# A change to a kernel

A Trainium2 kernel in Tile for eight cores. Each change is traced through the code before it is run; then its result is given, and at the end why.

## The inputs

From the reference program:

~~~python
D_MODEL = 1024
BATCH = 1
SEQ = 2048
DEPTH = 1
D_A = D_MODEL
D_B = D_MODEL
D_MIX = D_A + D_B
N_GROUPS_A = 8
N_HEADS_B = 8
HEAD_DIM_B = D_B // N_HEADS_B
CHUNK = 128
SHORT_CONV = 3
FILTER_EMB = 33
FILTER_HIDDEN = 64
DECAY_TARGET = 1e-2
FAST_DECAY_PCT = 0.3
SLOW_DECAY_PCT = 1.5
D_IN = 4 * D_A + 3 * D_B
EPS = 1e-6
kernel_name = "hyena_gmlp_parallel_hybrid_block"
_drawn_inputs = setup_float32
def setup_float32(seed: int = 0) -> dict:
    key = jax.random.key(0)
    ks = jax.random.split(key, 24)
    n = jax.random.normal
    f32 = jnp.float32
    return {
        "x": n(ks[0], (BATCH, SEQ, D_MODEL), f32),
        "pre_norm_w": 1.0 + 0.05 * n(ks[1], (D_MODEL,), f32),
        "w_in": n(ks[2], (D_MODEL, D_IN), f32) * D_MODEL ** -0.5,
        "conv_w": n(ks[3], (SHORT_CONV, 3 * D_A), f32) * SHORT_CONV ** -0.5,
        "conv_b": 0.01 * n(ks[4], (3 * D_A,), f32),
        "filt_w1": n(ks[5], (FILTER_EMB, FILTER_HIDDEN), f32) * FILTER_EMB ** -0.5,
        "filt_b1": 0.1 * n(ks[6], (FILTER_HIDDEN,), f32),
        "filt_freq1": 1.0 + 0.05 * n(ks[7], (FILTER_HIDDEN,), f32),
        "filt_w2": n(ks[8], (FILTER_HIDDEN, FILTER_HIDDEN), f32) * FILTER_HIDDEN ** -0.5,
        "filt_b2": 0.1 * n(ks[9], (FILTER_HIDDEN,), f32),
        "filt_freq2": 1.0 + 0.05 * n(ks[10], (FILTER_HIDDEN,), f32),
        "filt_w3": n(ks[11], (FILTER_HIDDEN, FILTER_HIDDEN), f32) * FILTER_HIDDEN ** -0.5,
        "filt_b3": 0.1 * n(ks[12], (FILTER_HIDDEN,), f32),
        "filt_freq3": 1.0 + 0.05 * n(ks[13], (FILTER_HIDDEN,), f32),
        "filt_w_out": n(ks[14], (FILTER_HIDDEN, 2 * D_A), f32) * FILTER_HIDDEN ** -0.5,
        "hyena_skip": 0.1 * n(ks[15], (D_A,), f32),
        "sgu_norm_w": 1.0 + 0.05 * n(ks[16], (D_B,), f32),
        "sgu_norm_b": 0.01 * n(ks[17], (D_B,), f32),
        "sgu_w": n(ks[18], (N_HEADS_B, CHUNK, CHUNK), f32) * CHUNK ** -0.5,
        "sgu_b": 1.0 + 0.05 * n(ks[19], (N_HEADS_B, CHUNK), f32),
        "w_out": n(ks[20], (D_MIX, D_MODEL), f32) * D_MIX ** -0.5,
        "post_norm_w": 1.0 + 0.05 * n(ks[21], (D_MODEL,), f32),
    }
def setup_float32(seed=0):
    import zlib
    import numpy as np
    out = dict(_drawn_inputs(seed))
    spreads = {}
    factors = {'conv_b': 59.329,
     'filt_w1': 2.876,
     'filt_b1': 8.0,
     'filt_freq1': 8.0,
     'filt_w2': 2.987,
     'filt_b2': 8.0,
     'filt_freq2': 8.0,
     'filt_w3': 2.784,
     'filt_b3': 8.0,
     'filt_freq3': 34.555,
     'sgu_norm_b': 8.0}
    for name, (base, spread) in spreads.items():
        noise = np.random.default_rng([zlib.crc32(name.encode()), seed]).standard_normal(out[name].shape)
        drawn = base * np.exp(spread * noise) if base else spread * noise
        out[name] = __import__('jax').numpy.asarray(drawn.astype(out[name].dtype))
    for name, factor in factors.items():
        out[name] = (out[name] * factor).astype(out[name].dtype)
    return out
def setup_inputs():
    return {k: jnp.asarray(v).astype(jnp.bfloat16) for k, v in setup_float32(0).items()}
~~~

## The kernel

This version passes the check below. Parts that the changes do not touch are left out, as marked.

~~~python
import math
import ml_dtypes
import numpy as np
from concourse import bass, mybir
from concourse.libnrt import PhysicalAddress, get_dma_mask_from_physical, logical_to_physical_core_id
F32 = mybir.dt.float32
BF = mybir.dt.bfloat16
AF = mybir.ActivationFunctionType
ALU = mybir.AluOpType
ADD, SUB, MUL = ALU.add, ALU.subtract, ALU.mult
L, D = 2048, 1024
EPS = 1e-6
CORES = ("core_a", "core_b", "hbm")
GROUP = [list(range(8))]
MAGIC = 1.5 * 2.0**23
TWO_PI_DOWN = 6.283185
def input_shard_spec():
    return {
        "x": (None, CORES, None),
        "hyena_skip": (CORES,),
        "sgu_norm_w": (CORES,),
        "sgu_norm_b": (CORES,),
        "sgu_w": (CORES, None, None),
        "sgu_b": (CORES, None),
    }
def _tables():
    n = 4096
    k1 = np.arange(256)
    p = np.arange(128)
    ft = np.zeros((128, 8, 2, 512), np.float64)
    gt = np.zeros((128, 8, 4, 256), np.float64)
    n1 = np.arange(256)
    for n2 in range(8):
        for kt in range(2):
            th = 2 * np.pi * np.outer(8 * (kt * 128 + p) + n2, k1 + 0.5) / n
            ft[:, n2, kt, :256] = np.cos(th)
            ft[:, n2, kt, 256:] = -np.sin(th)
            th = 2 * np.pi * np.outer(kt * 128 + p + 0.5, 8 * n1 + n2) / n
            gt[:, n2, kt] = (2 / n) * np.cos(th)
            gt[:, n2, 2 + kt] = -(2 / n) * np.sin(th)
    f32 = np.float32
    bands = 16
    t = np.linspace(0.0, 1.0, L, dtype=f32)[:, None]
    w = (f32(2.0 * math.pi) * np.arange(L, dtype=f32)[:, None] / f32(L)).astype(f32)
    f = np.linspace(1e-4, bands - 1, bands, dtype=f32)[None, :]
    fw = (f * w).astype(f32)
    z = np.concatenate([t, np.cos(fw), -np.sin(fw)], axis=-1).astype(f32)
    z2 = np.zeros((97, 1024), f32)
# ... lines 49 to 74 stand in the diff
    with tc.sbuf_pool(name="sb", bufs=1) as sb, tc.psum_pool(name="psp", bufs=8) as psp:
        def tl(name, shape, dt=BF, tag=None):
            return sb.tile(shape, dt, name=name, tag=tag or name)
        def ps(shape=(128, 512), dt=F32):
            return psp.tile(list(shape), dt, name="ps", tag="ps")
# ... lines 80 to 114 stand in the diff
            def load_w(g, slot=None):
                wg[g] = tl(f"wg{g}", [128, 8, 128], tag=f"wgs{g if slot is None else slot}")
# ... lines 117 to 249 stand in the diff
                ph = ps((128, 2, 2, 128))
                for j in range(2):
                    T.matmul(
                        ph[:, j].rearrange("p d c -> p (d c)"),
                        lhsT=h3[64 * kt : 64 * kt + 64, n2 + j :: 8],
                        rhs=wsd[64 * kt : 64 * kt + 64].rearrange("p d c -> p (d c)"),
# ... lines 256 to 269 stand in the diff
            nc.sync.dma_start(out=sgw[:], in_=ins["sgu_w"][0])
            nbb = tl("nbb", [128, 128])
            nc.sync.dma_start(out=nbb[:], in_=ins["sgu_norm_b"][:].unsqueeze(0).broadcast_to([128, 128]))
# ... lines 273 to 313 stand in the diff
            nc.sync.dma_start(out=woutb[:], in_=wv[:, 8:16])
            post = tl("post", [128, 1024])
            nc.sync.dma_start(out=post[:], in_=ins["post_norm_w"][:].unsqueeze(0).broadcast_to([128, 1024]))
            KV = tl("KV", [128, 2, 2, 8, 2, 128])
            def filt_dft(m):
                for n2 in range(0, 8, 2):
                    pk = ps((128, 2, 2, 128))
                    for j in range(2):
                        for kt in range(2):
                            T.matmul(
                                pk[:, j].rearrange("p d c -> p (d c)"),
                                lhsT=ft[:, n2 + j, kt, m * 128 : m * 128 + 128],
                                rhs=sd[:, kt, n2 + j].rearrange("p d c -> p (d c)"),
                                start=(kt == 0), stop=(kt == 1),
                            )
                    S.copy(KV[:, m // 2, m % 2, n2 : n2 + 2], pk[:])
            R2 = math.sqrt(0.5)
            NP = 24
            STRIPS = ((V, 0, 128 - NP), (P, 128 - NP, 128))
            bft = {}
            for nm, n, tag in (
                ("a", 4, "f1"), ("b", 4, "f2"), ("cx", 4, "bcx"), ("bx", 4, "bbx"), ("cd", 2, "cd"), ("dd", 2, "dd"),
                ("pq", 2, "pq"), ("fg", 2, "fg"), ("fh", 2, "cd"),
            ):
                bft[nm] = (n, tag)
            def dft8(E, lo, hi, A, B, x_t, key, swap=False):
                r, i = (1, 0) if swap else (0, 1)
                w = hi - lo
                pool_s = "" if E is V else "p"
                def tt(o, p, q, op):
                    E.tensor_tensor(o, p, q, op)
                def ten(nm):
                    n, tag = bft[nm]
                    return sb.tile([128, 2, 2, n, w], BF, name=f"{key}{nm}{pool_s}", tag=f"{tag}{pool_s}")
                def at(t, ri, l, n=1):
                    return t[:, ri, :, l : l + n]
                def ab(t, l, n=1):
                    return t[:, :, :, l : l + n].rearrange("p a b n w -> p (a b) n w")
                def xa(ri, l, n=1):
                    return x_t[:, ri, :, l : l + n, lo:hi]
                def xab(l, n=1):
                    return x_t[:, :, :, l : l + n, lo:hi].rearrange("p a b n w -> p (a b) n w")
                aa, bb = ten("a"), ten("b")
                for o, op in ((aa, ADD), (bb, SUB)):
                    for ri in range(2):
                        tt(at(o, ri, 0, 4), A(ri, 0, 4), A(ri, 4, 4), op)
                if B is None:
# ... lines 361 to 367 left out
                cd, dd, pq = ten("cd"), ten("dd"), ten("pq")
# ... lines 369 to 382 left out
                fg, fh = ten("fg"), ten("fh")
# ... lines 384 to 386 left out
                tt(at(fg, i, 1), at(bb, i, 0), at(bx, r, 2), ADD)
                tt(at(fh, r, 0), at(pq, r, 0), at(pq, i, 1), ADD)
                tt(at(fh, i, 0), at(pq, i, 0), at(pq, r, 1), SUB)
                tt(at(fh, r, 1), at(pq, r, 0), at(pq, i, 1), SUB)
                tt(at(fh, i, 1), at(pq, r, 1), at(pq, i, 0), ADD)
                tt(xab(1), ab(fg, 0), ab(fh, 0), ADD)
                tt(xab(5), ab(fg, 0), ab(fh, 0), SUB)
                tt(xab(3), ab(fg, 1), ab(fh, 1), SUB)
                tt(xab(7), ab(fg, 1), ab(fh, 1), ADD)
# ... lines 396 to 398 left out
            for kt in range(2):
                pt = ps((128, 8, 128), BF)
                for n2 in range(8):
                    T.transpose(pt[:, n2], u[:, kt * 1024 + n2 : kt * 1024 + 1024 : 8], ident[:])
                V.tensor_copy(ut[:, kt], pt[:])
            filt_dft(3)
            kx = tl("kx", [128, 2, 2, 8, 128])
            for E, lo, hi in STRIPS:
                dft8(
                    E, lo, hi, lambda ri, l, n: KV[:, ri, :, l : l + n, ri, lo:hi],
                    lambda ri, l, n: KV[:, ri, :, l : l + n, 1 - ri, lo:hi], kx, "kd",
                )
            va = tl("va", [128, 2, 2, 8, 128])
            for m in range(4):
                for nh in range(2):
                    pv = ps((128, 4, 128))
                    for j in range(4):
                        n2 = nh * 4 + j
                        for kt in range(2):
                            T.matmul(
                                pv[:, j], lhsT=ft[:, n2, kt, m * 128 : m * 128 + 128], rhs=ut[:, kt, n2],
                                start=(kt == 0), stop=(kt == 1),
                            )
                    S.copy(va[:, m // 2, m % 2, nh * 4 : nh * 4 + 4], pv[:])
            sdf = sd[:].rearrange("p a b c d -> p (a b c d)")
            S.activation(out=sdf, in_=sdf, func=AF.Abs)
            wouta = tl("wouta", [128, 8, 1024], tag="ft")
            nc.sync.dma_start(out=wouta[:], in_=wv[:, 0:8])
            gt = tl("gt", [128, 8, 4, 256], tag="KV")
            for hh in range(2):
                nc.sync.dma_start(out=gt[:, 4 * hh : 4 * hh + 4], in_=gt_d[:, 4 * hh : 4 * hh + 4])
            ux = tl("ux", [128, 2, 2, 8, 128])
            for E, lo, hi in STRIPS:
                dft8(E, lo, hi, lambda ri, l, n: va[:, ri, :, l : l + n, lo:hi], None, ux, "ud")
            V.tensor_tensor(sd[:, :, :, 0], sd[:, :, :, 0], sd[:, :, :, 1], ALU.max)
            ptw = ps((128, 128), BF)
# ... lines 435 to 468 stand in the diff
            P.tensor_tensor(rs2[:], rs[:], mhalf[:], ALU.pow)
            yx = tl("yx", [128, 2, 2, 8, 128], tag="va")
            for E, lo, hi in STRIPS:
                sfx = "" if E is V else "p"
                w = hi - lo
                mm = [
                    sb.tile([128, 2, 8, w], BF, name=f"m{k}{sfx}", tag=f"{tag}{sfx}")
                    for k, tag in enumerate(("f1", "f2", "bcx", "bbx"))
                ]
                def z(t, ri):
                    return t[:, ri, :, :, lo:hi]
                E.tensor_tensor(mm[0][:], z(ux, 0), z(kx, 0), MUL)
                E.tensor_tensor(mm[1][:], z(ux, 1), z(kx, 1), MUL)
                E.tensor_tensor(z(yx, 0), mm[0][:], mm[1][:], SUB)
# ... lines 483 to 498 stand in the diff
                for j in range(4):
                    T.matmul(pmx[:, j], lhsT=sgv[:, tb * 4 + j], rhs=sgwt[:], start=True, stop=True)
                V.scalar_tensor_tensor(
# ... lines 502 to 512 stand in the diff
            with tc.collective(replica_groups=GROUP, shared_outs=[yb_all[:]], sems=1) as cc:
                for a in range(2):
                    cc.remote_dma_broadcast_einops(
                        yb_all[:, a], yb[:, a * 1024 : a * 1024 + 1024], remote_sem=cc.sems[0],
# ... lines 517 to 597 stand in the diff
                phys = [logical_to_physical_core_id(base + q, arm.node_id_4, trn_type="TRN2") for q in range(8)]
                pa = PhysicalAddress.from_phys(phys[0], node_id=arm.node_id_4)
# ... lines 600 to 609 stand in the diff
~~~

## The check

Each version is built for the chip and then run in the instruction-level simulator with its race detector on. The run must end, and the outputs must be finite and agree with the reference within bounds. A version can fail by a data race, a semaphore race, a deadlock, NaN or inf, wrong values, a read of memory that it has not written, or a refusal by the build. The simulator fills memory that was never written with NaN and refuses most reads of bytes that still belong to an earlier tile. Tile gives a tile its slot at its first write; tiles of one tag take their slots in the order in which the code first writes them, while other ready work may be reordered; a deadlock over slots is found when the kernel is built.

## Change 1, to the kernel above

~~~diff
--- before.py
+++ after.py
@@ -49,26 +49,30 @@
     z2[0:33] = z[:1024].T
     z2[64:97] = z[1024:].T
     deltas = np.abs(np.linspace(math.log(1e-2) / 1.5, math.log(1e-2) / 0.3, D, dtype=f32)).astype(f32)
-    negt = np.zeros((128, 2, 8), f32)
-    for kt in range(2):
-        for n2 in range(8):
-            negt[:, kt, n2] = -t[1024 * kt + 8 * p + n2, 0]
+    t1 = (np.arange(L) / (L - 1)).astype(f32)
+    decl = np.stack([t1[8 * p], np.ones(128, f32)])
+    decr = np.zeros((2, 16, D), f32)
+    for i in range(16):
+        decr[0, i] = -deltas
+        decr[1, i] = -deltas * t1[1024 * (i // 8) + i % 8]
     return (
         ft.astype(ml_dtypes.bfloat16),
         gt.astype(ml_dtypes.bfloat16),
         z2,
-        deltas[None, :],
-        np.concatenate([np.eye(128, dtype=f32), negt.reshape(128, 16)], axis=1),
+        decl,
+        decr,
+        np.eye(128, dtype=f32),
     )
 def kernel(tc, ins, outs):
     nc = tc.nc
     V, S, P, T = nc.vector, nc.scalar, nc.gpsimd, nc.tensor
     out = outs[0]
-    ft_np, gt_np, z2_np, del_np, cst_np = _tables()
+    ft_np, gt_np, z2_np, decl_np, decr_np, cst_np = _tables()
     ft_d = nc.inline_tensor(ft_np, name="ftab")
     gt_d = nc.inline_tensor(gt_np, name="gtab")
     z2_d = nc.inline_tensor(z2_np, name="ztab")
-    del_d = nc.inline_tensor(del_np, name="dtab")
+    decl_d = nc.inline_tensor(decl_np, name="dltab")
+    decr_d = nc.inline_tensor(decr_np, name="drtab")
     cst_d = nc.inline_tensor(cst_np, name="ctab")
     ET = mybir.EngineType
     SYNC = mybir.DependencyInfo(mybir.DependencyClass.Sync, mybir.DependencyReason.DATA)
@@ -80,35 +84,35 @@
         with tc.manual_schedule(engines={ET.PE, ET.DVE, ET.Activation, ET.SP, ET.Pool}):
             xs = tl("xs", [128, 2, 1024])
             xv = ins["x"][0].rearrange("(q a) f -> q a f", a=2)
-            for E, a in ((nc.sync, 0), (nc.scalar, 1)):
-                E.dma_start(out=xs[:, a], in_=xv[:, a])
-            cst = tl("cst", [128, 144], F32)
+            for a in range(2):
+                nc.sync.dma_start(out=xs[:, a], in_=xv[:, a])
+            cst = tl("cst", [128, 128], F32)
             nc.scalar.dma_start(out=cst[:], in_=cst_d[:])
+            z2 = tl("z2", [97, 1024], F32, "f1")
+            nc.scalar.dma_start(out=z2[:], in_=z2_d[:])
             rows = tl("rows", [14, 128])
             wsm = tl("wsm", [64, 3, 64])
-            z2 = tl("z2", [97, 1024], F32, "f1")
-            nc.scalar.dma_start(out=z2[:], in_=z2_d[:])
-            nc.scalar.dma_start(out=wsm[0:33, 0], in_=ins["filt_w1"][:, :])
             def vec2(E, i, nm):
                 E.dma_start(
                     out=rows[i : i + 1].rearrange("p (h c) -> p h c", h=2),
                     in_=ins[nm][:].unsqueeze(0).unsqueeze(0).broadcast_to([1, 2, 64]),
                 )
-            vec2(nc.scalar, 0, "filt_b1")
-            vec2(nc.scalar, 1, "filt_freq1")
-            P.dma_start(out=rows[6:14, :], in_=ins["pre_norm_w"][:].rearrange("(a c) -> a c", a=8))
+            nc.sync.dma_start(out=wsm[0:33, 0], in_=ins["filt_w1"][:, :])
+            vec2(nc.sync, 0, "filt_b1")
+            vec2(nc.sync, 1, "filt_freq1")
+            nc.sync.dma_start(out=rows[6:14, :], in_=ins["pre_norm_w"][:].rearrange("(a c) -> a c", a=8))
             vec2(P, 2, "filt_b2")
             vec2(P, 3, "filt_freq2")
             vec2(P, 4, "filt_b3")
             vec2(P, 5, "filt_freq3")
             pid = nc.sync.partition_id()
             ch = bass.ds(pid * 128, 128)
+            dl = tl("dl", [2, 128], F32)
+            dr = tl("dr", [2, 16, 128], F32)
+            nc.sync.dma_start(out=dl[:], in_=decl_d[:])
+            nc.sync.dma_start(out=dr[:], in_=decr_d[:, :, ch])
             for i in (1, 2):
                 nc.sync.dma_start(out=wsm[:, i], in_=ins[f"filt_w{i + 1}"][:, :])
-            delt = tl("delt", [128, 128], F32)
-            nc.sync.dma_start(out=delt[:], in_=del_d[:, ch].broadcast_to([128, 128]))
-            wo = tl("wo", [64, 2, 128])
-            nc.sync.dma_start(out=wo[:], in_=ins["filt_w_out"].rearrange("j (d c) -> j d c", d=2)[:, :, ch])
             w_view = ins["w_in"].rearrange("(kt p) n -> p kt n", p=128)
             G_X0, G_X1, G_V, G_GATE, G_U, G_SV, G_SG = range(7)
             wg = {}
@@ -117,133 +121,164 @@
                 return nc.sync.dma_start(out=wg[g][:], in_=w_view[:, :, bass.ds(pid * 128 + g * 1024, 128)])
             load_w(G_V)
             load_w(G_X1)
+            wo = tl("wo", [64, 2, 128])
+            nc.sync.dma_start(out=wo[:], in_=ins["filt_w_out"].rearrange("j (d c) -> j d c", d=2)[:, :, ch])
             rowsb = tl("rowsb", [14, 128])
             nc.sync.dma_start(out=rowsb[0:9, :], in_=ins["conv_w"].rearrange("k (g c) -> (k g) c", g=3)[:, ch])
             nc.sync.dma_start(out=rowsb[9:12, :], in_=ins["conv_b"][:].rearrange("(g c) -> g c", g=3)[:, ch])
             nc.sync.dma_start(out=rowsb[12:13, :], in_=ins["hyena_skip"][:].unsqueeze(0))
             nc.sync.dma_start(out=rowsb[13:14, :], in_=ins["sgu_norm_w"][:].unsqueeze(0))
-            mhalf = tl("mhalf", [128, 16], F32)
-            V.memset(mhalf[:], -0.5)
-            ones_c = tl("ones_c", [128, 1])
-            V.memset(ones_c[:], 1.0)
-            ones_r = tl("ones_r", [1, 128])
-            V.memset(ones_r[:], 1.0)
+            epsc = tl("epsc", [128, 1], F32)
+            V.memset(epsc[:], EPS)
+            dummy = tl("dummy", [128, 1], F32)
+            S.activation(out=dummy[:], in_=epsc[:], func=AF.Sqrt)
             wf = tl("wf", [128, 3, 128], F32)
             V.memset(wf[:], 0.0)
-            cA = {}
+            mhalf = tl("mhalf", [128, 16], F32)
+            P.memset(mhalf[:], -0.5)
+            ones_c = tl("ones_c", [128, 1])
+            P.memset(ones_c[:], 1.0)
+            ones_r = tl("ones_r", [1, 128])
+            P.memset(ones_r[:], 1.0)
+            cA, cB, cC = {}, {}, {}
             for g in (G_V, G_X1):
-                cA[g] = tl(f"cA{g}", [128, 2048])
-                V.memset(cA[g][:, 0:1], 0.0)
+                cA[g] = tl(f"cA{g}", [128, 2050])
+                cB[g] = tl(f"cB{g}", [128, 2048])
+                cC[g] = tl(f"cC{g}", [128, 33])
+                P.memset(cA[g][:, 0:1], 0.0)
+                P.memset(cC[g][:, 32:33], 0.0)
+            ident = tl("ident", [128, 128])
+            V.tensor_copy(ident[:], cst[:])
             junk = tl("junk", [128, 1024], tag="junk")
             ss = tl("ss", [128, 2], F32)
-            for a in range(2):
-                S.activation(out=junk[:], in_=xs[:, a], func=AF.Square, accum_out=ss[:, a : a + 1])
-            ident = tl("ident", [128, 128])
-            V.tensor_copy(ident[:], cst[:, 0:128])
-            negt = cst[:, 128:144]
+            S.activation(out=junk[:], in_=xs[:, 0], func=AF.Square, accum_out=ss[:, 0:1])
+            xn = tl("xn", [128, 2, 1024], tag="us")
+            V.scalar_tensor_tensor(xn[:, 1], xs[:, 1], 1.0, xs[:, 1], MUL, MUL, accum_out=ss[:, 1:2])
             rstd = tl("rstd", [128, 2], F32)
-            V.tensor_scalar(ss[:], ss[:], 1.0 / D, EPS, MUL, ADD)
-            P.tensor_tensor(rstd[:], ss[:], mhalf[:, 0:2], ALU.pow)
-            for hh in range(2):
-                V.tensor_copy(wf[64 * hh : 64 * hh + 33, 0, 64 * hh : 64 * hh + 64], wsm[0:33, 0])
+            S.activation(out=rstd[:], in_=ss[:], func=AF.Sqrt, scale=1.0 / D, bias=epsc[:])
             pc = ps((128, 14), BF)
             T.transpose(pc[:], rows[:], ident[0:14, 0:14])
             cols = tl("cols", [128, 14], F32)
-            V.tensor_copy(cols[:], pc[:])
             frs = tl("frs", [128, 3], F32)
-            for i in range(3):
-                V.tensor_scalar(frs[:, i : i + 1], cols[:, 2 * i + 1 : 2 * i + 2], 1.0 / (2.0 * math.pi), None, MUL)
-            xn = tl("xn", [128, 2, 1024], tag="us")
+            V.reciprocal(rstd[:], rstd[:])
             for a in range(2):
                 V.tensor_scalar(xn[:, a], xs[:, a], rstd[:, a : a + 1], None, MUL)
+            V.tensor_copy(cols[:], pc[:])
+            for hh in range(2):
+                V.tensor_copy(wf[64 * hh : 64 * hh + 33, 0, 64 * hh : 64 * hh + 64], wsm[0:33, 0])
             hs = [z2, tl("h0", [128, 1024], F32, "f2"), tl("h1", [128, 1024], F32, "f1"), tl("h2", [128, 1024], tag="junk2")]
             mlp_ps = {}
             def mlp_mm(i, c):
                 kk = 97 if i == 0 else 128
                 p = mlp_ps[(i, c)] = ps()
                 T.matmul(p[:], lhsT=wf[0:kk, i], rhs=hs[i][0:kk, c * 512 : c * 512 + 512], start=True, stop=True)
-            def mlp_act(i, c):
-                sl = slice(c * 512, c * 512 + 512)
-                p = mlp_ps[(i, c)]
-                ar = sb.tile([128, 512], F32, name=f"ar{i}{c}", tag=("bcx", "bbx")[c])
-                am = sb.tile([128, 512], F32, name=f"am{i}{c}", tag=("fg", "pq")[c])
-                V.tensor_scalar(ar[:], p[:], cols[:, 2 * i : 2 * i + 1], frs[:, i : i + 1], ADD, MUL)
-                V.tensor_scalar(am[:], ar[:], MAGIC, None, ADD)
-                V.scalar_tensor_tensor(ar[:], am[:], MAGIC, ar[:], SUB, SUB)
-                S.activation(out=hs[i + 1][:, sl], in_=ar[:], func=AF.Sin, scale=-TWO_PI_DOWN)
-            mine = tl("mine", [128, 8, 256])
-            for half in range(2):
-                pt = ps((128, 4, 256), BF)
-                for j in range(4):
-                    kt = 4 * half + j
+            def mlp_dve(i):
+                ar = [sb.tile([128, 512], F32, name=f"ar{i}{c}", tag=("bcx", "bbx")[c]) for c in range(2)]
+                am = [sb.tile([128, 512], F32, name=f"am{i}{c}", tag=("fg", "pq")[c]) for c in range(2)]
+                for c in range(2):
+                    V.tensor_scalar(ar[c][:], mlp_ps[(i, c)][:], cols[:, 2 * i : 2 * i + 1], frs[:, i : i + 1], ADD, MUL)
+                for c in range(2):
+                    V.tensor_scalar(am[c][:], ar[c][:], MAGIC, None, ADD)
+                for c in range(2):
+                    V.scalar_tensor_tensor(ar[c][:], am[c][:], MAGIC, ar[c][:], SUB, SUB)
+                return ar
+            def mlp_sin(i, ar):
+                for c in range(2):
+                    S.activation(out=hs[i + 1][:, c * 512 : c * 512 + 512], in_=ar[c][:], func=AF.Sin, scale=-TWO_PI_DOWN)
+            mine = tl("mine", [128, 4, 8, 64])
+            for q in range(4):
+                pt = ps((128, 2, 256), BF)
+                for j in range(2):
+                    kt = 2 * q + j
                     for a in range(2):
                         T.transpose(pt[:, j, a * 128 : a * 128 + 128], xn[:, a, kt * 128 : kt * 128 + 128], ident[:])
-                for j in range(4):
-                    kt = 4 * half + j
-                    o = mine[:, kt].rearrange("p (q a) -> p a q", a=2)
-                    i_ = pt[:, j].rearrange("p (a q) -> p a q", a=2)
-                    if j % 2 == 0:
+                for j in range(2):
+                    kt = 2 * q + j
+                    o = mine[:, :, kt].rearrange("p j (q a) -> p a j q", a=2)
+                    i_ = pt[:, j].rearrange("p (a j q) -> p a j q", a=2, j=4)
+                    if q % 2 == 0:
                         V.tensor_scalar(o, i_, cols[:, 6 + kt : 7 + kt], None, MUL)
                     else:
                         S.activation(out=o, in_=i_, func=AF.Copy, scale=cols[:, 6 + kt : 7 + kt])
-            xg = tl("xg", [128, 4, 8, 2, 256], tag="xgall")
+            xg = tl("xg", [128, 4, 8, 512], tag="xgall")
             with tc.collective(replica_groups=GROUP, shared_outs=[xg[:, j] for j in range(4)], sems=4) as cc:
                 for j in range(4):
                     cc.remote_dma_broadcast_einops(
-                        xg[:, j], mine[:, 2 * j : 2 * j + 2], remote_sem=cc.sems[j], repeat="R p a f -> S p R a f"
+                        xg[:, j], mine[:, j].rearrange("p a b -> p (a b)"), remote_sem=cc.sems[j], repeat="R p f -> S p R f"
                     )
                 for j in range(4):
                     cc.wait_inc(cc.sems[j], 16, acquire=[xg[:, j]])
-            def xmv(kt, R0, nR):
-                return xg[:, kt // 2, R0 : R0 + nR, kt % 2]
-            def proj(g, tb, p):
-                for kt in range(8):
-                    T.matmul(
-                        p[:], lhsT=wg[g][:, kt], rhs=xmv(kt, 2 * tb, 2), start=(kt == 0), stop=(kt == 7),
-                        skip_group_check=True,
-                    )
+            V.tensor_scalar(frs[:], cols[:, 1:6:2], 1.0 / (2.0 * math.pi), None, MUL)
             for c in range(2):
                 mlp_mm(0, c)
-            for c in range(2):
-                mlp_act(0, c)
+            dec = tl("dec", [128, 16, 128])
+            for q in range(4):
+                pd = ps()
+                T.matmul(
+                    pd[:], lhsT=dl[:], rhs=dr[:, 4 * q : 4 * q + 4].rearrange("p a b -> p (a b)"), start=True, stop=True
+                )
+                S.activation(
+                    out=dec[:, 4 * q : 4 * q + 4].rearrange("p a b -> p (a b)"), in_=pd[:], func=AF.Exp
+                )
+            a0 = mlp_dve(0)
+            mlp_sin(0, a0)
             for hh in range(2):
                 V.tensor_copy(wf[64 * hh : 64 * hh + 64, 1:3, 64 * hh : 64 * hh + 64], wsm[:, 1:3])
-            for c in range(2):
-                mlp_mm(1, c)
-            for c in range(2):
-                mlp_act(1, c)
-            for c in range(2):
-                mlp_mm(2, c)
-            for c in range(2):
-                mlp_act(2, c)
             wsd = tl("wsd", [128, 2, 128])
             for hh in range(2):
                 V.tensor_tensor(wsd[64 * hh : 64 * hh + 64, 0], wo[:, 0], wo[:, 1], ADD)
                 V.tensor_tensor(wsd[64 * hh : 64 * hh + 64, 1], wo[:, 0], wo[:, 1], SUB)
+            for c in range(2):
+                mlp_mm(1, c)
             pcb = ps((128, 14), BF)
             T.transpose(pcb[:], rowsb[:], ident[0:14, 0:14])
             colb = tl("colb", [128, 14], F32)
             V.tensor_copy(colb[:], pcb[:])
-            dec = tl("dec", [128, 2, 8, 128])
-            for kt in range(2):
-                for n2 in range(8):
-                    i = kt * 8 + n2
-                    S.activation(out=dec[:, kt, n2], in_=delt[:], func=AF.Exp, scale=negt[:, i : i + 1])
-            pw = {}
-            first = [(g, tb) for tb in range(3) for g in (G_V, G_X1)]
-            for key in first:
-                pw[key] = ps()
-            mm0 = None
-            def wave(j):
-                nonlocal mm0
-                for g, tb in first:
-                    for k2 in range(2):
-                        kt = 2 * j + k2
-                        m = T.matmul(
-                            pw[(g, tb)][:], lhsT=wg[g][:, kt], rhs=xmv(kt, 2 * tb, 2), start=(kt == 0), stop=(kt == 7),
-                            skip_group_check=True,
-                        )
-                        mm0 = mm0 or m
+            mlp_sin(1, mlp_dve(1))
+            def tok(t, j):
+                return t.rearrange("p (R j i) -> p j R i", R=8, j=4)[:, j]
+            def rk(p):
+                return p.rearrange("p (R i) -> p R i", R=8)
+            def sub(t):
+                return t.rearrange("p (s i) -> p s i", i=64)
+            first_mm = []
+            def proj(g, j, p):
+                for kt in range(8):
+                    m = T.matmul(
+                        p[:], lhsT=wg[g][:, kt], rhs=xg[:, j, :, kt * 64 : kt * 64 + 64], start=(kt == 0), stop=(kt == 7)
+                    )
+                    first_mm.append(m)
+            def conv_piece(g, j, A, B, C):
+                p = ps()
+                proj(g, j, p)
+                pv = rk(p[:])
+                S.activation(
+                    out=tok(B[:], j), in_=pv, func=AF.Identity, scale=colb[:, 3 + g : 4 + g], bias=colb[:, 9 + g : 10 + g]
+                )
+                S.activation(out=tok(A[:, 1:2049], j), in_=pv, func=AF.Copy, scale=colb[:, g : g + 1])
+                S.activation(
+                    out=C[:, 0:32].rearrange("p (R j) -> p j R", j=4)[:, j], in_=pv[:, :, 0], func=AF.Copy,
+                    scale=colb[:, 6 + g : 7 + g],
+                )
+                b = tok(B[:], j)[:, :, 0:63]
+                V.scalar_tensor_tensor(b, pv[:, :, 1:64], colb[:, 6 + g : 7 + g], b, MUL, ADD)
+            def conv_in(A, B, j):
+                a = tok(A[:, 0:2048], j)[:, :, 1:63]
+                V.tensor_tensor(a, a, tok(B[:], j)[:, :, 1:63], ADD)
+            def conv_edge(A, B, C):
+                V.tensor_tensor(sub(B[:])[:, :, 63], sub(B[:])[:, :, 63], C[:, 1:33], ADD)
+                a = sub(A[:, 0:2048])[:, :, 0:64:63]
+                V.tensor_tensor(a, a, sub(B[:])[:, :, 0:64:63], ADD)
+            u = tl("u", [128, 2048])
+            def piece(j):
+                for g in (G_V, G_X1):
+                    conv_piece(g, j, cA[g], cB[g], cC[g])
+                for g in (G_V, G_X1):
+                    conv_in(cA[g], cB[g], j)
+                V.tensor_tensor(
+                    tok(u[:], j)[:, :, 1:63], tok(cA[G_V][:, 0:2048], j)[:, :, 1:63],
+                    tok(cA[G_X1][:, 0:2048], j)[:, :, 1:63], MUL,
+                )
             sd = tl("sd", [128, 2, 8, 2, 128])
             h3 = hs[3]
             def taps(kt, n2):
@@ -256,14 +291,15 @@
                         start=True, stop=True,
                     )
                 V.tensor_tensor(
-                    sd[:, kt, n2 : n2 + 2], ph[:], dec[:, kt, n2 : n2 + 2].unsqueeze(2).broadcast_to([128, 2, 2, 128]), MUL
-                )
-            wave(0)
+                    sd[:, kt, n2 : n2 + 2], ph[:],
+                    dec[:, kt * 8 + n2 : kt * 8 + n2 + 2].unsqueeze(2).broadcast_to([128, 2, 2, 128]), MUL,
+                )
+            piece(0)
             ft = tl("ft", [128, 8, 2, 512])
             for q in range(4):
                 d = nc.sync.dma_start(out=ft[:, 2 * q : 2 * q + 2], in_=ft_d[:, 2 * q : 2 * q + 2])
                 if q == 0:
-                    tc.add_manual_dep(d.ins, mm0.ins.name, SYNC, reason="bulk loads follow the gather")
+                    tc.add_manual_dep(d.ins, first_mm[0].ins.name, SYNC, reason="bulk loads follow the gather")
             for g in (G_SV, G_SG, G_U):
                 load_w(g)
             sgw = tl("sgw", [128, 128])
@@ -273,41 +309,25 @@
             sgb = tl("sgb", [1, 128])
             nc.sync.dma_start(out=sgb[:], in_=ins["sgu_b"][:, :])
             wv = ins["w_out"].rearrange("(a p) n -> p a n", p=128)
-            for i in range(1, 4):
-                taps((i - 1) // 2, 4 * ((i - 1) % 2))
-                taps((i - 1) // 2, 4 * ((i - 1) % 2) + 2)
-                wave(i)
-            taps(1, 4)
-            taps(1, 6)
+            for c in range(2):
+                mlp_mm(2, c)
+            mlp_sin(2, mlp_dve(2))
+            piece(1)
+            for n2 in range(0, 8, 2):
+                taps(0, n2)
+            piece(2)
+            for n2 in range(0, 8, 2):
+                taps(1, n2)
             fix = tl("fix", [1, 128], F32)
             V.tensor_tensor(fix[:], sd[0:1, 0, 0, 0], sd[0:1, 0, 0, 1], ADD)
-            V.tensor_scalar(
-                sd[0:1, 0, 0], fix[:].unsqueeze(1).broadcast_to([1, 2, 128]), 0.5, None, MUL
+            V.tensor_scalar(sd[0:1, 0, 0], fix[:].unsqueeze(1).broadcast_to([1, 2, 128]), 0.5, None, MUL)
+            piece(3)
+            for g in (G_V, G_X1):
+                conv_edge(cA[g], cB[g], cC[g])
+            V.tensor_tensor(
+                sub(u[:])[:, :, 0:64:63], sub(cA[G_V][:, 0:2048])[:, :, 0:64:63],
+                sub(cA[G_X1][:, 0:2048])[:, :, 0:64:63], MUL,
             )
-            def conv_evac(g, tb, p, A, B):
-                s0 = tb * 512
-                n = 512 if tb < 3 else 511
-                S.activation(out=A[:, s0 + 1 : s0 + 1 + n], in_=p[:, 0:n], func=AF.Copy, scale=colb[:, g : g + 1])
-                S.activation(
-                    out=B[:, s0 : s0 + 512], in_=p[:], func=AF.Identity, scale=colb[:, 3 + g : 4 + g], bias=colb[:, 9 + g : 10 + g]
-                )
-            def conv_dve(g, tb, p, A, B):
-                s0 = tb * 512
-                V.tensor_tensor(A[:, s0 : s0 + 512], A[:, s0 : s0 + 512], B[:, s0 : s0 + 512], ADD)
-                lo = 1 if tb == 0 else 0
-                o = A[:, s0 - 1 + lo : s0 + 511]
-                V.scalar_tensor_tensor(o, p[:, lo:512], colb[:, 6 + g : 7 + g], o, MUL, ADD)
-            cB = {g: tl(f"cB{g}", [128, 2048]) for g in (G_V, G_X1)}
-            u = tl("u", [128, 2048])
-            for tb in range(4):
-                for g in (G_V, G_X1):
-                    if tb == 3:
-                        pw[(g, 3)] = ps()
-                        proj(g, 3, pw[(g, 3)])
-                    conv_evac(g, tb, pw[(g, tb)], cA[g], cB[g])
-                    conv_dve(g, tb, pw[(g, tb)], cA[g], cB[g])
-                lo, hi = max(0, tb * 512 - 2), (tb * 512 + 510 if tb < 3 else 2048)
-                V.tensor_tensor(u[:, lo:hi], cA[G_V][:, lo:hi], cA[G_X1][:, lo:hi], MUL)
             load_w(G_X0, G_V)
             load_w(G_GATE, G_X1)
             woutb = tl("woutb", [128, 8, 1024])
@@ -435,34 +455,29 @@
             T.transpose(ptw[:], sgw[:], ident[:])
             sgwt = tl("sgwt", [128, 128])
             S.copy(sgwt[:], ptw[:])
+            mv = tl("mv", [128, 16, 2], F32)
+            st6 = tl("st6", [128, 16, 6], F32)
+            sgv = tl("sgv", [128, 16, 128], tag="cB1")
+            svt = tl("svt", [128, 2048], tag="cB2")
+            for j in range(4):
+                p = ps()
+                proj(G_SV, j, p)
+                S.copy(tok(svt[:], j), rk(p[:]))
+            for q in range(2):
+                pv = ps((128, 8, 128), BF)
+                for j in range(8):
+                    c = q * 8 + j
+                    T.transpose(pv[:, j], svt[:, c * 128 : c * 128 + 128], ident[:])
+                S.copy(sgv[:, q * 8 : q * 8 + 8], pv[:])
             pb = ps((128, 128))
             T.matmul(pb[:], lhsT=nbb[:], rhs=sgwt[:], start=True, stop=False)
             T.matmul(pb[:], lhsT=ones_r[:], rhs=sgb[:], start=False, stop=True)
             bias_t = tl("bias_t", [128, 128], F32)
             S.copy(bias_t[:], pb[:])
-            mv = tl("mv", [128, 16, 2], F32)
-            st6 = tl("st6", [128, 16, 6], F32)
-            sgv = tl("sgv", [128, 16, 128], tag="cB1")
-            for q in range(4):
-                pv = ps((128, 4, 128))
-                for j in range(4):
-                    c = q * 4 + j
-                    for kt in range(8):
-                        T.matmul(
-                            pv[:, j], lhsT=xg[:, kt // 2, c // 2, kt % 2, (c % 2) * 128 : (c % 2) * 128 + 128],
-                            rhs=wg[G_SV][:, kt], start=(kt == 0), stop=(kt == 7),
-                        )
-                S.copy(sgv[:, q * 4 : q * 4 + 4], pv[:])
-                for j in range(4):
-                    c = q * 4 + j
-                    V.bn_stats(st6[:, c], pv[:, j])
-                    V.bn_aggr(mv[:, c], st6[:, c])
-            pl1 = ps((128, 1))
-            for i in range(16):
-                T.matmul(pl1[:], lhsT=sd[:, i // 8, i % 8, 0], rhs=ones_c[:], start=(i == 0), stop=(i == 15))
-            il1 = tl("il1", [128, 1], F32)
-            V.tensor_scalar(il1[:], pl1[:], EPS, None, ADD)
-            V.reciprocal(il1[:], il1[:])
+            for c in range(16):
+                V.bn_stats(st6[:, c], sgv[:, c])
+            for c in range(16):
+                V.bn_aggr(mv[:, c], st6[:, c])
             rs = tl("rs", [128, 16], F32)
             V.tensor_scalar(rs[:], mv[:, :, 1], EPS, None, ADD)
             rs2 = tl("rs2", [128, 16], F32)
@@ -483,16 +498,40 @@
                 E.tensor_tensor(mm[2][:], z(ux, 0), z(kx, 1), MUL)
                 E.tensor_tensor(mm[3][:], z(ux, 1), z(kx, 0), MUL)
                 E.tensor_tensor(z(yx, 1), mm[2][:], mm[3][:], ADD)
+            A0, B0, C0 = tl("cA0", [128, 2050], tag="cA1"), tl("cB0", [128, 2048]), tl("cC0", [128, 33])
+            P.memset(A0[:, 0:1], 0.0)
+            P.memset(C0[:, 32:33], 0.0)
+            for j in range(4):
+                conv_piece(G_X0, j, A0, B0, C0)
+            P.tensor_tensor(sub(B0[:])[:, :, 63], sub(B0[:])[:, :, 63], C0[:, 1:33], ADD)
+            P.tensor_tensor(A0[:, 0:2048], A0[:, 0:2048], B0[:], ADD)
             for c in range(16):
                 V.tensor_scalar(sgv[:, c], sgv[:, c], mv[:, c, 0:1], rs2[:, c : c + 1], SUB, MUL)
+            pl1 = ps((128, 1))
+            for i in range(16):
+                T.matmul(pl1[:], lhsT=sd[:, i // 8, i % 8, 0], rhs=ones_c[:], start=(i == 0), stop=(i == 15))
+            il1 = tl("il1", [128, 1], F32)
+            V.tensor_scalar(il1[:], pl1[:], EPS, None, ADD)
+            V.reciprocal(il1[:], il1[:])
             gate = tl("gate", [128, 2048], tag="cA2")
-            for tb in range(4):
+            for j in range(4):
                 p = ps()
-                proj(G_SG, tb, p)
-                S.activation(out=gate[:, tb * 512 : tb * 512 + 512], in_=p[:], func=AF.Silu)
+                proj(G_SG, j, p)
+                S.activation(out=tok(gate[:], j), in_=rk(p[:]), func=AF.Silu)
+            wx = tl("wx", [128, 2, 2, 8, 128], tag="ux")
+            for E, lo, hi in STRIPS:
+                dft8(E, lo, hi, lambda ri, l, n: yx[:, ri, :, l : l + n, lo:hi], None, wx, "yd", swap=True)
+            us = tl("us", [128, 2048])
+            S.activation(out=us[:], in_=u[:], func=AF.Copy, scale=colb[:, 12:13])
+            gu = tl("gu", [128, 2048], tag="cB2")
+            for j in range(4):
+                p = ps()
+                proj(G_U, j, p)
+                S.copy(tok(gu[:], j), rk(p[:]))
+                P.tensor_tensor(tok(gu[:], j), tok(gu[:], j), tok(gate[:], j), MUL)
             yb = tl("yb", [128, 2048], tag="sd")
             ybv = yb[:].rearrange("p (a q) -> p q a", a=2)
-            mix = tl("mix", [128, 2048], tag="cB2")
+            mix = tl("mix", [128, 2048], tag="f2")
             for tb in range(4):
                 sl = slice(tb * 512, tb * 512 + 512)
                 pmx = ps((128, 4, 128))
@@ -502,11 +541,10 @@
                     mix[:, sl].rearrange("p (a b) -> p a b", a=4), pmx[:], colb[:, 13:14],
                     bias_t[:].unsqueeze(1).broadcast_to([128, 4, 128]), MUL, ADD,
                 )
-                V.tensor_tensor(mix[:, sl], mix[:, sl], gate[:, sl], MUL)
-                p = ps()
-                proj(G_U, tb, p)
+            for tb in range(4):
+                sl = slice(tb * 512, tb * 512 + 512)
                 V.tensor_tensor(
-                    ybv[:, tb * 256 : tb * 256 + 256], p[:].rearrange("p (q a) -> p q a", a=2),
+                    ybv[:, tb * 256 : tb * 256 + 256], gu[:, sl].rearrange("p (q a) -> p q a", a=2),
                     mix[:, sl].rearrange("p (q a) -> p q a", a=2), MUL,
                 )
             yb_all = tl("yb_all", [128, 2, 8, 128], tag="dec")
@@ -517,81 +555,67 @@
                         rearrange="R p (S f) -> S p R f", strict_dest=True,
                     )
                 cc.wait_inc(cc.sems[0], 32, acquire=[yb_all[:]])
-            wx = tl("wx", [128, 2, 2, 8, 128], tag="ux")
-            for E, lo, hi in STRIPS:
-                dft8(E, lo, hi, lambda ri, l, n: yx[:, ri, :, l : l + n, lo:hi], None, wx, "yd", swap=True)
             hg = tl("hg", [128, 2048], tag="mine")
-            A0, B0 = tl("cA0", [128, 2048], tag="cA1"), tl("cB0", [128, 2048], tag="cB1")
-            V.memset(A0[:, 0:1], 0.0)
-            for tb in range(4):
+            for j in range(4):
                 p = ps()
-                proj(G_X0, tb, p)
-                conv_evac(G_X0, tb, p, A0, B0)
-                conv_dve(G_X0, tb, p, A0, B0)
-            for tb in range(4):
-                sl = slice(tb * 512, tb * 512 + 512)
-                p = ps()
-                proj(G_GATE, tb, p)
-                S.activation(out=hg[:, sl], in_=p[:], func=AF.Silu)
-            V.tensor_tensor(hg[:], A0[:], hg[:], MUL)
-            us = tl("us", [128, 2048])
-            S.activation(out=us[:], in_=u[:], func=AF.Copy, scale=colb[:, 12:13])
+                proj(G_GATE, j, p)
+                S.activation(out=tok(hg[:], j), in_=rk(p[:]), func=AF.Silu)
+                V.tensor_tensor(tok(hg[:], j), tok(A0[:, 0:2048], j), tok(hg[:], j), MUL)
+            S.activation(out=dummy[:], in_=epsc[:], func=AF.Sqrt)
             y1 = tl("y1", [128, 2, 1024], tag="ut")
             usv = us[:].rearrange("p (n m a) -> p a m n", a=2, m=4)
             gxv = hg[:].rearrange("p (q a) -> p a q", a=2)
             ya_all = tl("ya_all", [128, 2, 8, 128], tag="cB2")
-            for a in range(2):
-                y1v = y1[:, a].rearrange("p (n m) -> p m n", m=4)
-                for nh in range(2):
-                    py = ps((128, 2, 256))
-                    for j in range(2):
-                        n2 = 2 * (nh * 2 + j) + a
-                        for m in range(4):
-                            T.matmul(
-                                py[:, j], lhsT=wx[:, m // 2, m % 2, n2], rhs=gt[:, n2, m], start=(m == 0), stop=(m == 3)
-                            )
-                    V.scalar_tensor_tensor(
-                        y1v[:, nh * 2 : nh * 2 + 2], py[:], il1[:], usv[:, a, nh * 2 : nh * 2 + 2], MUL, ADD
+            with tc.collective(replica_groups=GROUP, shared_outs=[ya_all[:, a] for a in range(2)], sems=2) as cc:
+                for a in range(2):
+                    y1v = y1[:, a].rearrange("p (n m) -> p m n", m=4)
+                    for nh in range(2):
+                        py = ps((128, 2, 256))
+                        for j in range(2):
+                            n2 = 2 * (nh * 2 + j) + a
+                            for m in range(4):
+                                T.matmul(
+                                    py[:, j], lhsT=wx[:, m // 2, m % 2, n2], rhs=gt[:, n2, m], start=(m == 0), stop=(m == 3)
+                                )
+                        V.scalar_tensor_tensor(
+                            y1v[:, nh * 2 : nh * 2 + 2], py[:], il1[:], usv[:, a, nh * 2 : nh * 2 + 2], MUL, ADD
+                        )
+                    V.tensor_tensor(y1[:, a], y1[:, a], gxv[:, a], MUL)
+                    cc.remote_dma_broadcast_einops(
+                        ya_all[:, a], y1[:, a], remote_sem=cc.sems[a], rearrange="R p (S f) -> S p R f", strict_dest=True
                     )
-                V.tensor_tensor(y1[:, a], y1[:, a], gxv[:, a], MUL)
-                with tc.collective(replica_groups=GROUP, shared_outs=[ya_all[:, a]], sems=1) as cc:
-                    cc.remote_dma_broadcast_einops(
-                        ya_all[:, a], y1[:, a], remote_sem=cc.sems[0], rearrange="R p (S f) -> S p R f", strict_dest=True
-                    )
-                    cc.wait_inc(cc.sems[0], 16, acquire=[ya_all[:, a]])
+                for a in range(2):
+                    cc.wait_inc(cc.sems[a], 16, acquire=[ya_all[:, a]])
             ob = tl("ob", [128, 2, 1024], tag="cA1")
             ss2 = tl("ss2", [128, 2, 2], F32)
-            po = {}
+            sr = tl("sr", [128, 2], F32)
             for a in range(2):
-                for h in range(2):
-                    po[(a, h)] = ps()
-                    for R in range(8):
-                        T.matmul(
-                            po[(a, h)][:], lhsT=yb_all[:, a, R], rhs=woutb[:, R, h * 512 : h * 512 + 512],
-                            start=(R == 0), stop=False, skip_group_check=True,
-                        )
-            for a in range(2):
-                for h in range(2):
-                    for R in range(8):
-                        T.matmul(
-                            po[(a, h)][:], lhsT=ya_all[:, a, R], rhs=wouta[:, R, h * 512 : h * 512 + 512],
-                            start=False, stop=(R == 7), skip_group_check=True,
-                        )
-                    S.activation(
-                        out=junk[:, h * 512 : h * 512 + 512], in_=po[(a, h)][:], func=AF.Square, accum_out=ss2[:, a, h : h + 1]
-                    )
-                sa = sb.tile([128, 1], F32, name="sa", tag=f"sa{a}")
-                V.tensor_tensor(sa[:], ss2[:, a, 0:1], ss2[:, a, 1:2], ADD)
-                V.tensor_scalar(sa[:], sa[:], 1.0 / D, EPS, MUL, ADD)
-                sr = sb.tile([128, 1], F32, name="sr", tag=f"sr{a}")
-                P.tensor_tensor(sr[:], sa[:], mhalf[:, 0:1], ALU.pow)
+                po = [ps(), ps()]
+                for src, w in ((yb_all, woutb), (ya_all, wouta)):
+                    for h in range(2):
+                        for R in range(8):
+                            T.matmul(
+                                po[h][:], lhsT=src[:, a, R], rhs=w[:, R, h * 512 : h * 512 + 512],
+                                start=(R == 0 and w is woutb), stop=(R == 7 and w is wouta), skip_group_check=True,
+                            )
+                        if w is wouta:
+                            S.activation(
+                                out=junk[:, h * 512 : h * 512 + 512], in_=po[h][:], func=AF.Square,
+                                accum_out=ss2[:, a, h : h + 1],
+                            )
+                sa = ss2[:, a, 0:1]
+                V.tensor_tensor(sa, sa, ss2[:, a, 1:2], ADD)
+                S.activation(out=sr[:, a : a + 1], in_=sa, func=AF.Sqrt, scale=1.0 / D, bias=epsc[:])
+                V.reciprocal(sr[:, a : a + 1], sr[:, a : a + 1])
                 for h in range(2):
                     sl = slice(h * 512, h * 512 + 512)
-                    V.scalar_tensor_tensor(ob[:, a, sl], po[(a, h)][:], sr[:], post[:, sl], MUL, MUL)
+                    V.scalar_tensor_tensor(ob[:, a, sl], po[h][:], sr[:, a : a + 1], post[:, sl], MUL, MUL)
                     V.tensor_tensor(ob[:, a, sl], ob[:, a, sl], xs[:, a, sl], ADD)
-        og = tl("og", [128, 2, 8, 1024], tag="xgall")
-        ov = out[0].rearrange("(r q a) f -> q a r f", r=8, a=2)
-        with tc.collective(replica_groups=GROUP, shared_outs=[og[:, 0], og[:, 1]], sems=2) as cc:
+        og = tl("og", [128, 2, 2, 8, 512], tag="xgall")
+        ov = out[0].rearrange("(r q a) (h f) -> q a h r f", r=8, a=2, h=2)
+        with tc.collective(
+            replica_groups=GROUP, shared_outs=[og[:, a, h] for a in range(2) for h in range(2)], sems=4
+        ) as cc:
             for arm in tc.SwitchCoreId([ET.Pool, ET.SP], n=512):
                 r = arm.logical % 8
                 base = arm.logical - r
@@ -600,10 +624,13 @@
                 masks = [get_dma_mask_from_physical(q, phys[0]) for q in phys]
                 tot = sum(bin(q).count("1") for q in masks)
                 for a in range(2):
-                    cc.remote_dma(
-                        og[:, a, r], ob[:, a], remote_sem=cc.sems[a], pid=pa.pnc, routing_id=pa.rid, dma_engine_mask=masks[r]
-                    )
+                    for h in range(2):
+                        cc.remote_dma(
+                            og[:, a, h, r], ob[:, a, h * 512 : h * 512 + 512], remote_sem=cc.sems[2 * a + h], pid=pa.pnc,
+                            routing_id=pa.rid, dma_engine_mask=masks[r],
+                        )
                 if r == 0:
                     for a in range(2):
-                        cc.wait_inc(cc.sems[a], tot, acquire=[og[:, a]])
-                        nc.sync.dma_start(out=ov[:, a], in_=og[:, a])
+                        for h in range(2):
+                            cc.wait_inc(cc.sems[2 * a + h], tot, acquire=[og[:, a, h]])
+                            nc.sync.dma_start(out=ov[:, a, h], in_=og[:, a, h])
~~~

### Trace

1. Hunks in diff order.
 - Tables: `negt` and `deltas` give way to `decl` (2,128) and `decr` (2,16,1024). `cst` shrinks to 128 columns.
 - Loads: `xs` goes on the sync queue. New tiles are `dl` [2,128] F32 and `dr` [2,16,128] F32; `delt` goes; `wo` moves later.
 - Start: new `epsc`, `dummy`, and `cC` (33 columns). `cA` becomes 2050 columns and the norm uses Sqrt. `mine` becomes [128,4,8,64] and `xg` [128,4,8,512].
 - Decay by matmul into `pd`; convolution by `conv_piece`, `conv_in` and `conv_edge`; new tap order.
 - SGU: `svt` on tag `cB2`, then transposes.
 - Second half: `A0` on `cA1`, `B0` on a new tag `cB0`, `C0` on `cC0`, `gu` on `cB2`, `mix` on `f2`; `wx` is made earlier.
 - End: `ya_all` under one collective with two semaphores; `po` two banks at a time; `og` [128,2,2,8,512] with four semaphores.

2. Is the decay the same function? `decl` holds t1[8p] and 1. `decr` holds -deltas and -deltas*t1[1024*(i//8)+i%8]. The product is -deltas*(8p + 1024*kt + n2)/2047 with i = 8*kt + n2. For i=0, 9 and 15 the offsets are 0, 1025 and 1031, which agree with the old `negt`. `pd` is 512 fp32, one bank. `taps` reads `dec[:, kt * 8 + n2 : kt * 8 + n2 + 2]`. Closed by the index.

3. Is token order kept through the gather? `pt` column a*128+q is local token 2q+a. `"p (a j q) -> p a j q"` gives q = 32j + q', and `mine[:, :, kt]` takes it at j, 2q'+a, so piece j holds tokens 64j to 64j+63. `xg[:, j, :, kt * 64 : kt * 64 + 64]` gives eight ranks of 64 columns, which `tok` puts at 256R + 64j + i. Four waits of 16 go with four broadcasts, one semaphore each. Closed.

4. Are the convolution edges complete? Piece j writes A at offset i+1, B at i, and C at 4R+j. `b = tok(B[:], j)[:, :, 0:63]` receives the next token for i=0..62. `conv_in` completes offsets 1 to 62, all from its own piece. `conv_edge` adds `C[:, 1:33]` to offset 63, then takes offsets 0 and 63 by `0:64:63`. For sub-block 0, A[0] is the memset zero; for sub-block 31, C[32] is the memset zero. A[2048] is written and not read. `u` offsets 0 and 63 follow `conv_edge`. For X0 the Pool add covers all 2048 columns after the edge add. Closed.

5. Are operands legal? The Pool instructions added read only SBUF tiles (`gu`, `gate`, `A0`, `B0`, `C0`). VectorE reads at most one PSUM input in each new line. The `pv` transposes fill (128,8,128) bf16, 2048 bytes, one bank, in even runs. `epsc` is memset before Sqrt reads it as bias. `scalar_tensor_tensor(... accum_out=ss[:, 1:2])` relies on the accumulator adding the squares; the Trainium skill does not say which operation this instruction folds with, so a small doubt remains.

6. Does any tag have an older tile used after the newer one's first write?
 - `cB2`: cB[2], then `svt`, last read by the transposes, then `gu`, last read for `yb`, then `ya_all`.
 - `cA1`: cA[1], `A0`, `ob`; `A0` ends at `hg`.
 - `f2`: h0, the dft and product tiles, then `mix` after the `wx` transform.
 - `sd`: `pl1` reads before `yb` is written.
 - `ux`: the products read before `wx`.
 Each order runs forward, so no slot cycle is seen.

7. Do the collectives and the last groups count right? `ya_all[:, a]` waits 16 on its own semaphore, after both broadcasts are issued. `og[:, a, h]` uses semaphore 2a+h with `tot`, and `ov[:, a, h]` has shape q, r, f to match. `po` starts only on `woutb` with R=0 and stops on `wouta` with R=7, one bank each. Closed.

8. Does the pool still fit? The pool has `bufs=1`, so each tag keeps one slot of its largest tile. Bytes per partition:
 - xs 4096, cst 512, rows 256, wsm 384: 5248.
 - f1 4096, f2 4096; bcx and bbx 2*2*4*104*2 = 3328 each; cd and dd 1664 each; pq and fg 2048 each: 22272, total 27520.
 - Pool strip of 24: four at 768, four at 384: 4608, total 32128.
 - dl 512, dr 16*128*4 = 8192: total 40832.
 - five weight slots (2, 1, 5, 6, 4) at 2048: total 51072.
 - wo 512, rowsb 256, wf 1536, mhalf 64: total 53440.
 - cA 2*4100, cB 2*4096, cC 2*66: total 69964.
 - ident 256, junk 2048, us 4096, junk2 2048, mine 4096: total 82508.
 - xgall 32768: total 115276.
 - dec 4096, wsd 512, u 4096, sd 8192: total 132172.
 - ft 16384: total 148556.
 - sgw, nbb, sgb 256 each, fix 512: total 149836.
 - woutb 16384, post 2048, KV 16384: total 184652.
 - ut 4096 (as `y1` on that tag), kx, va, ux 8192 each: total 213324.
 - sgwt 256, bias_t 512, mv 128, st6 384: total 214604.
 - cB0 4096: total 218700, before the remaining tiny tiles.

9. What is the limit? The Trainium skill's SBUF page gives 224 KiB active per partition, less 16 KiB of DMA-descriptor scratch: 208 KiB, 212992 bytes. The total is 5708 bytes above it. A tile of two partitions does not save: its bytes are reserved on all partitions, so `dr` costs its full 8192.

10. Does the same sum let the passing kernel through? Without `dl`, `dr`, `cB0` and the `cC` tiles, with `delt` 512 and 144 columns of `cst`, it comes to about 206.3 thousand bytes, below 212992. The change adds about 12.4 thousand against about 6.6 thousand free. The two dominant terms are `dr` at 8192 and `B0` taken off `cB1` to its own slot at 4096. The suspicion follows to a failure, unless the allocator leaves more room than 208 KiB.

11. Weighing. Indices, edges, slot orders and semaphore counts close; the accumulator operation of step 5 is a minor doubt. The space sum is met first, at the build, and does not depend on the schedule. The forecast is that the build refuses the kernel for lack of SBUF space; the uncertainty is the exact limit, which the printed lines do not show.

Verdict before the run: the build refuses it (chance of passing: 36 in 100).

### Result

The version was refused by the build.

~~~text
ValueError: Not enough space for pool "sb" with 214.5625 kb per partition, max_allocated=0 in MemoryType.SB. There was 207.8740234375 kb per partition left
Pool allocated at kernel.py:89
~~~

## Trying a fix

Steps 8 to 10 found this: pool "sb" asks 214.5625 kb against 207.8740234375, 6.69 kb over. Giving `dr` (8 kb, reserved on all partitions) a slot of an existing larger tag is enough alone; `ft` fits, because it is first written after the decay matmuls, and `B0` keeps its overlap.

~~~diff
--- before.py
+++ after.py
@@ -109,5 +109,5 @@
             ch = bass.ds(pid * 128, 128)
             dl = tl("dl", [2, 128], F32)
-            dr = tl("dr", [2, 16, 128], F32)
+            dr = tl("dr", [2, 16, 128], F32, "ft")
             nc.sync.dma_start(out=dl[:], in_=decl_d[:])
             nc.sync.dma_start(out=dr[:], in_=decr_d[:, :, ch])
~~~

The `ft` slot stays at 16384 bytes, so the pool falls by 8 kb to 206.5625, below 207.874. The four `pd` matmuls, the only readers of `dr`, precede `piece(0)`, whose first matmul the first `ft` load already awaits; no slot cycle arises. The order is `dr`, `ft`, `wouta`. What remains is what the refusal hid: the accumulator of `scalar_tensor_tensor`, compute inside the `ya_all` collective, and the new convolution pieces. Chance of passing: 77 in 100.

The patched version passed the check.

The run confirms that the pool builds with `dr` on the `ft` slot and that the rest of change 1 passes the check; the patched version was not run on a chip. The patch cures the fault and gives up nothing of the change. It adds no wait beyond the one that `add_manual_dep` already places on the first `ft` load, since the `pd` matmuls come earlier on TensorE. No other place needs mending.

## Why change 1 failed

The fault is SBUF space. The rule comes from the code and the allocator: the pool has `bufs=1`, `tl` gives each tile its own tag unless one is named, so each tag keeps one slot of its largest tile, and a low partition count saves nothing. Before the change, `delt` at 512 bytes did the work of `dr`, and `B0` stood on the existing tag `cB1`; that kept the same pool within the limit.

On a chip. The build refuses this version, so no program exists and nothing reaches a chip.

The trace in hindsight. The forecast was right. Step 8 decided it: 218700 bytes recounts correctly for the tiles it lists, and the tiny tiles and padding left out make up the remaining 1012 bytes to 219712.

Step 9 is false in "208 KiB, 212992 bytes": the message gives about 212863. Its "5708 bytes above it" is really 6849. Step 10's "about 6.6 thousand free" inherits that limit and omits the tiny tiles; recounted with them and padding to 32 bytes, the passing kernel takes 207168 bytes, not "about 206.3 thousand", and about 5.7 thousand is free. By the same recount the change adds 12544 bytes, slightly more than the "about 12.4 thousand" of step 10.

Step 5's doubt on `accum_out=ss[:, 1:2]` is settled for the check: that line stands in the patched version, which passed.

To carry over. When a change adds SBUF tiles to a nearly full one-buffer pool, total every tag's largest tile in bytes per partition, padding included, and count a tile of few partitions at its full free size. If the total is over, look for a tag whose slot is idle over the new tile's life: a slot at least as large takes the tile at no cost in space, and a smaller one grows only by the difference.
